# A change to a kernel

A Trainium2 kernel in Tile. Each change is traced through the code before it is run; then its result is given, and at the end why.

## The inputs

From the reference program:

~~~python
D_MODEL = 1024
BATCH = 1
SEQ = 1024
DEPTH = 1
GRID_W = 64
CTX_LEN = 256
LRU_WIDTH = 1024
LRU_HEADS = 8
LRU_HEAD_DIM = LRU_WIDTH // LRU_HEADS
LRU_C = 8.0
CONV_WIDTH = 4
CONV_PAD_LEFT = 2
CONV_PAD_RIGHT = CONV_WIDTH - 1 - CONV_PAD_LEFT
FOURIER_WIDTH = 512
FOURIER_GROUPS = 4
FOURIER_GROUP_DIM = FOURIER_WIDTH // FOURIER_GROUPS
N_BRANCHES = 2
IN_COLS = 2 * LRU_WIDTH + FOURIER_WIDTH + N_BRANCHES * D_MODEL
D_FF = 4 * D_MODEL
N_MOD = 6
EPS = 1e-6
POS_MAX_PERIOD = 10000.0
kernel_name = "hybrid_rglru_fnet_dit_block"
_drawn_inputs = setup_inputs
def setup_inputs(seed: int = 0) -> dict:
    key = jax.random.key(seed)
    ks = jax.random.split(key, 24)
    f32 = jnp.float32
    nrm = lambda k, shape, fan_in: jax.random.normal(k, shape, f32) * (fan_in ** -0.5)
    u = jax.random.uniform(ks[12], (DEPTH, 2, LRU_WIDTH), f32, minval=0.9, maxval=0.999)
    s = u ** (1.0 / LRU_C)
    lam = jnp.log(s) - jnp.log1p(-s)
    return {
        "x": jax.random.normal(ks[0], (BATCH, SEQ, D_MODEL), f32),
        "c": jax.random.normal(ks[1], (BATCH, D_MODEL), f32),
        "ctx": jax.random.normal(ks[2], (BATCH, CTX_LEN, D_MODEL), f32),
        "c_ctx": jax.random.normal(ks[3], (D_MODEL,), f32),
        "w_mod": nrm(ks[4], (DEPTH, D_MODEL, N_MOD * D_MODEL), D_MODEL),
        "b_mod": 0.01 * jax.random.normal(ks[5], (DEPTH, N_MOD * D_MODEL), f32),
        "g_mix": 1.0 + 0.05 * jax.random.normal(ks[6], (DEPTH, D_MODEL), f32),
        "w_in": nrm(ks[7], (DEPTH, D_MODEL, IN_COLS), D_MODEL),
        "conv_w": nrm(ks[8], (DEPTH, CONV_WIDTH, LRU_WIDTH), CONV_WIDTH),
        "conv_b": 0.01 * jax.random.normal(ks[9], (DEPTH, LRU_WIDTH), f32),
        "w_a": nrm(ks[10], (DEPTH, 2, LRU_HEADS, LRU_HEAD_DIM, LRU_HEAD_DIM), LRU_HEAD_DIM),
        "b_a": 0.01 * jax.random.normal(ks[11], (DEPTH, 2, LRU_WIDTH), f32),
        "w_x": nrm(ks[13], (DEPTH, 2, LRU_HEADS, LRU_HEAD_DIM, LRU_HEAD_DIM), LRU_HEAD_DIM),
        "b_x": 0.01 * jax.random.normal(ks[14], (DEPTH, 2, LRU_WIDTH), f32),
        "lam": lam,
        "w_lru_out": nrm(ks[15], (DEPTH, LRU_WIDTH, D_MODEL), LRU_WIDTH),
        "w_f_out": nrm(ks[16], (DEPTH, FOURIER_WIDTH, D_MODEL), FOURIER_WIDTH),
        "w_out": nrm(ks[17], (DEPTH, D_MODEL, D_MODEL), D_MODEL),
        "g_mlp": 1.0 + 0.05 * jax.random.normal(ks[18], (DEPTH, D_MODEL), f32),
        "w1": nrm(ks[19], (DEPTH, D_MODEL, D_FF), D_MODEL),
        "w2": nrm(ks[20], (DEPTH, D_FF, D_MODEL), D_FF),
        "g_final": 1.0 + 0.05 * jax.random.normal(ks[21], (D_MODEL,), f32),
    }
def setup_inputs(seed=0):
    import zlib
    import numpy as np
    out = dict(_drawn_inputs(seed))
    spreads = {}
    factors = {'conv_b': 4.135, 'b_a': 55.934, 'b_x': 22.208}
    for name, (base, spread) in spreads.items():
        noise = np.random.default_rng([zlib.crc32(name.encode()), seed]).standard_normal(out[name].shape)
        drawn = base * np.exp(spread * noise) if base else spread * noise
        out[name] = __import__('jax').numpy.asarray(drawn.astype(out[name].dtype))
    for name, factor in factors.items():
        out[name] = (out[name] * factor).astype(out[name].dtype)
    return out
~~~

## The kernel

This version passes the check below.

~~~python
import math
from contextlib import ExitStack, contextmanager
import numpy as np
import concourse.bass as bass
import concourse.tile as tile
from concourse import mybir
from concourse._compat import with_exitstack
from concourse.masks import make_identity
F32 = mybir.dt.float32
F32R = mybir.dt.float32r
BF16 = mybir.dt.bfloat16
I32 = mybir.dt.int32
AF = mybir.ActivationFunctionType
ALU = mybir.AluOpType
P = 128
D = 1024
T = 1024
TC = 256
TL = T + TC
KT = 8
FF = 4096
HB = 512
NK = 258
PAGE = 1032
EPS = 1e-6
PRIO = 600
GC0 = math.sqrt(2.0 / math.pi)
GC1 = GC0 * 0.044715
V_C, V_CC, V_GMIX, V_GMLP, V_CW, V_CB, V_BA, V_BX, V_LAM = 0, 8, 16, 24, 32, 64, 72, 88, 104
V_SH1, V_SC1, V_SH2, V_SC2 = 120, 128, 136, 144
NV = 152
WIN_UY, WIN_UF, WIN_GA, WIN_GB = 8, 16, 20, 28
def f32(ap):
    return ap.bitcast(F32)
@with_exitstack
def block_kernel(es: ExitStack, tc: tile.TileContext, a, out):
    nc = tc.nc
    V, S, PE = nc.vector, nc.scalar, nc.tensor
    dma = nc.sync.dma_start
    const = es.enter_context(tc.tile_pool(name="const", bufs=1))
    wp = es.enter_context(tc.tile_pool(name="wp", bufs=3))
    sm = es.enter_context(tc.tile_pool(name="sm", bufs=4))
    pg = es.enter_context(tc.tile_pool(name="pg", bufs=24))
    psum = es.enter_context(tc.tile_pool(name="psum", bufs=3, space=bass.MemoryType.PSUM))
    dram = es.enter_context(tc.tile_pool(name="dram", bufs=1, space=bass.MemoryType.DRAM))
    uid = [0]
    def nm(s):
        uid[0] += 1
        return f"{s}_{uid[0]}"
    def page(shape, dt=F32, pool=None, tag="s"):
        return (pool or pg).tile(shape, dt, tag=tag, name=nm("pg"))
    def mm_ps():
        return psum.tile([P, 1024], F32, tag="mm", name=nm("mm"))
    def sm_ps():
        return psum.tile([P, HB], F32, tag="sm", name=nm("smp"), bufs=2)
    def wr_tile():
        return wp.tile([P, 1024], F32, tag="wr", name=nm("wr"))
    def tiny(w, dt=F32):
        return sm.tile([P, 32], dt, tag="tiny", name=nm("tiny"), bufs=12)[:, 0:w]
    def split(src, hi, lo):
        return S.activation(hi, src, AF.Copy), V.tensor_tensor(lo, src, f32(hi), ALU.subtract)
    @contextmanager
    def after(*ops):
        with ExitStack() as st:
            for o in ops:
                st.enter_context(tc.issue_after(o.ins))
            yield
    class Stream:
        def __init__(self, items):
            self.items, self.raw, self.done, self.i = items, [], [], 0
        def take(self, prio=PRIO):
            if prio is not None:
                with tc.high_priority(offset=prio):
                    self.ahead()
            w = self.done[self.i]
            self.done[self.i] = None
            self.i += 1
            return w
        def ahead(self, split_to=None, load_to=None):
            while len(self.raw) < min(self.i + 4 if load_to is None else load_to, len(self.items)):
                src, shape = self.items[len(self.raw)]
                r = wr_tile()[:, 0:shape[1] * shape[2]]
                dma(r, src)
                self.raw.append(r)
            while len(self.done) < min(self.i + 3 if split_to is None else split_to, len(self.items)):
                j = len(self.done)
                r, shape = self.raw[j], self.items[j][1]
                h, l = (wp.tile([P, 1024], F32R, tag=t, name=nm(t), bufs=n)[:, 0:shape[1] * shape[2]]
                        for t, n in (("wh", 3), ("wl", 3)))
                if shape[1] == 5:
                    V.tensor_tensor(r[:, 256:512], r[:, 0:256], r[:, 256:512], ALU.add)
                    V.scalar_tensor_tensor(r[:, 0:256], r[:, 0:256], 2.0, r[:, 256:512], ALU.mult, ALU.subtract)
                split(r, h, l)
                self.done.append([t.rearrange("p (a b) -> p a b", b=shape[2]) for t in (h, l)])
    W8 = (P, KT, P)
    order = [(a["win"][WIN_UF + g], W8) for g in range(4)]
    order += [(a["win"][WIN_GA + m], W8) for m in range(KT - 1)]
    order += [(a["win"][0], W8), (a["win"][WIN_GA + KT - 1], W8)]
    for h in range(KT):
        order.append((a["wg"][h], (P, 4, P)))
        if h + 1 < KT:
            order.append((a["win"][h + 1], W8))
        order += [(a["win"][WIN_UY + h], W8), (a["wf"][h], (P, 5, P)), (a["win"][WIN_GB + h], W8)]
    order += [(a["wlo"][m], W8) for m in range(KT)]
    order += [(a["w1"][f], W8) for f in range(FF // P)]
    weights = Stream(order)
    def passes(w, x):
        return ((w[0], x[0]), (w[0], x[1]), (w[1], x[0]))
    ident = const.tile([P, P], F32, name="ident")
    make_identity(nc, ident)
    ones = const.tile([P, P], F32, name="ones")
    V.memset(ones, 1.0)
    eps = const.tile([P, 1], F32, name="eps")
    V.memset(eps, EPS)
    pv = const.tile([P, NV], F32, name="pv")
    half = const.tile([P, 48], F32, name="half")
    def col(i, t=pv):
        return t[:, i:i + 1]
    def prep_vectors():
        for r0, n in ((0, 120), (120, 32)):
            raw = wp.tile([P, 1024], F32, tag="wr", name=nm("wr"))[:, 0:P]
            dma(raw[0:n], a["vecs"][r0:r0 + n])
            ps = sm_ps()
            PE.transpose(ps[:, 0:n], raw[0:n], ident[0:n, 0:n])
            V.tensor_copy(pv[:, r0:r0 + n], ps[:, 0:n])
        t = tiny(16)
        S.activation(t, pv[:, 0:16], AF.Tanh, scale=0.5)
        V.scalar_tensor_tensor(t, t, 1.0, pv[:, 0:16], ALU.add, ALU.mult)
        V.tensor_scalar(silu, t, 0.5, None, ALU.mult)
        V.tensor_scalar(half[:, 0:32], pv[:, V_BA:V_BA + 32], 0.5, None, ALU.mult)
        t2 = tiny(16)
        V.tensor_scalar(t2[:, 0:8], pv[:, V_SC1:V_SC1 + 8], 1.0, None, ALU.add)
        V.tensor_tensor(gb[:, 0:8], t2[:, 0:8], pv[:, V_GMIX:V_GMIX + 8], ALU.mult)
        V.tensor_scalar(t2[:, 8:16], pv[:, V_SC2:V_SC2 + 8], 1.0, None, ALU.add)
        V.tensor_tensor(gb[:, 8:16], t2[:, 8:16], pv[:, V_GMLP:V_GMLP + 8], ALU.mult)
    silu = const.tile([P, 16], F32, name="silu")
    gb = const.tile([P, 16], F32, name="gb")
    lneg = const.tile([P, 16], F32, name="lneg")
    lhalf = const.tile([P, 16], F32, name="lhalf")
    def prep_lam():
        lam = pv[:, V_LAM:V_LAM + 16]
        ab, z, d, s2, acc = tiny(16), tiny(16), tiny(16), tiny(16), tiny(16)
        V.scalar_tensor_tensor(ab, lam, -1.0, lam, ALU.mult, ALU.max)
        S.activation(z, ab, AF.Exp, scale=-1.0)
        V.tensor_scalar(d, z, 2.0, None, ALU.add)
        V.reciprocal(d, d)
        V.tensor_tensor(z, z, d, ALU.mult)
        V.tensor_tensor(s2, z, z, ALU.mult)
        V.tensor_scalar(acc, s2, 1.0 / 17, 1.0 / 15, ALU.mult, ALU.add)
        for k in (13, 11, 9, 7, 5, 3, 1):
            V.tensor_tensor(acc, acc, s2, ALU.mult)
            V.tensor_scalar(acc, acc, 1.0 / k, None, ALU.add)
        V.tensor_tensor(acc, acc, z, ALU.mult)
        V.tensor_scalar(d, lam, -1.0, 0.0, ALU.mult, ALU.max)
        V.scalar_tensor_tensor(acc, acc, 2.0, d, ALU.mult, ALU.add)
        V.tensor_scalar(lneg, acc, -4.0, None, ALU.mult)
        V.tensor_scalar(lhalf, acc, -2.0, None, ALU.mult)
    def rstd(ss):
        r = tiny(ss.shape[1])
        S.activation(r, ss, AF.Sqrt, scale=1.0 / D, bias=eps)
        V.reciprocal(r, r)
        return r
    def square_sum(src, dst):
        j = sm.tile([P, 1024], BF16, tag="jk", name=nm("jk"), bufs=2)
        S.activation(j[:, 0:src.shape[1]], src, AF.Square, accum_out=dst)
    ga_d = dram.tile([KT, P, T], F32, name="ga_d")
    z_d = dram.tile([KT, P, T], F32, name="z_d")
    gt_d = dram.tile([2, D], F32, name="gt_d")
    gyb_d = dram.tile([KT, P, T], F32, name="gyb_d")
    mod = const.tile([P, 64], F32, name="mod")
    M_SH1, M_GS1, M_SHC, M_GSC, M_SH2, M_GS2 = 0, 8, 16, 24, 32, 40
    def gemv_load(kp, new):
        wm = [new([P, 2, 4 * P]) for _ in range(4)]
        for i in range(4):
            dma(wm[i], a["wm0"][kp, :, 2 * i:2 * i + 2, :])
        return wm
    def gemv_acc(wm, which, acc=None, ks=range(KT)):
        if acc is None:
            acc = sm.tile([P, 4 * P], F32, tag="acc", name=nm("acc"), bufs=2)
        for k in ks:
            sc = col(8 * which + k, silu)
            w = wm[k // 2][:, k % 2, :]
            if k == 0:
                V.tensor_scalar(acc, w, sc, None, ALU.mult)
            else:
                V.scalar_tensor_tensor(acc, w, sc, acc, ALU.mult, ALU.add)
        return acc
    def gemv_cols(kp, which, acc, ps=None):
        ps = sm_ps() if ps is None else ps
        for j in range(4):
            PE.matmul(ps[:, j:j + 1], acc[:, P * j:P * (j + 1)], ones[:, 0:1], start=True, stop=True)
        b, kt = (M_SH1, M_SHC)[which] + 2 * kp, 2 * kp
        d = mod[:, b + 8:b + 10]
        V.tensor_tensor(mod[:, b:b + 2], ps[:, 0:4:2], pv[:, V_SH1 + kt:V_SH1 + kt + 2], ALU.add)
        V.tensor_tensor(d, ps[:, 1:4:2], pv[:, V_GMIX + kt:V_GMIX + kt + 2], ALU.mult)
        V.tensor_tensor(d, d, gb[:, kt:kt + 2], ALU.add)
    class Gemvs:
        def __init__(self):
            self.order, self.k, self.acc = [1, 2, 0, 3], 0, None
        def steps(self, n, last=None):
            if self.k == KT:
                self.reduce()
            with after(*([last] if last else [])):
                for k in range(self.k, self.k + n):
                    if k == 0:
                        self.acc = wr_tile()
                    w = wr_tile()
                    dma(w, a["wm1"][k, :, self.order[0] * D:(self.order[0] + 1) * D])
                    if k == 0:
                        V.tensor_scalar(self.acc, w, col(k, silu), None, ALU.mult)
                    else:
                        V.scalar_tensor_tensor(self.acc, w, col(k, silu), self.acc, ALU.mult, ALU.add)
                    self.k = k + 1
        def reduce(self):
            c0 = self.order.pop(0)
            self.k = 0
            if c0 in (0, 3):
                self.rows(c0 // 3)
            else:
                self.cols(c0)
        def rows(self, i):
            br = wr_tile()
            dma(br, a["brow"][i].partition_broadcast(P))
            for h in range(2):
                s = slice(h * HB, (h + 1) * HB)
                ps = sm_ps()
                PE.matmul(ps, ones, self.acc[:, s], start=True, stop=True)
                V.tensor_tensor(br[:, s], br[:, s], ps, ALU.add)
            dma(gt_d[i:i + 1], br[0:1])
        def cols(self, c0):
            ps = sm_ps()
            for k in range(KT):
                PE.matmul(ps[:, k:k + 1], self.acc[:, k * P:(k + 1) * P], ones[:, 0:1], start=True, stop=True)
            if c0 == 1:
                V.tensor_tensor(mod[:, M_SH2:M_SH2 + 8], ps[:, 0:8], pv[:, V_SH2:V_SH2 + 8], ALU.add)
            else:
                d = mod[:, M_GS2:M_GS2 + 8]
                V.tensor_tensor(d, ps[:, 0:8], pv[:, V_GMLP:V_GMLP + 8], ALU.mult)
                V.tensor_tensor(d, d, gb[:, 8:16], ALU.add)
    gv = Gemvs()
    hT = [[page([P, T], F32R) for _ in range(2)] for _ in range(KT)]
    hC, ab = [], []
    a64 = const.tile([P, 2, 2, NK], F32R, tag="gt", name="a64")
    def lat_mm(ps, w, k):
        for i, (l, r) in enumerate(passes(w, hT[k])):
            for h in range(2):
                PE.matmul(ps[:, h * HB:(h + 1) * HB], l[:, k, :], r[:, h * HB:(h + 1) * HB],
                          start=k == 0 and i == 0, stop=k == KT - 1 and i == 2)
    def mm_lat(prio=PRIO):
        w = weights.take(prio)
        ps = mm_ps()
        for k in range(KT):
            lat_mm(ps, w, k)
        return ps
    with tc.tile_pool(name="xp", bufs=17, reuse_waits="tile") as xp:
        def xpage(shape, dt=F32):
            return page(shape, dt, xp, "x")
        er, ersel, ec2 = xpage([16, HB]), xpage([16, T]), xpage([P, HB])
        prep_vectors()
        for t, n in ((er, "er"), (ersel, "sel"), (ec2, "ec2")):
            dma(t, a[n])
        ers, selr = xpage([16, 2, HB], F32R), xpage([16, T], F32R)
        V.tensor_copy(selr, ersel)
        split(er, ers[:, 0], ers[:, 1])
        xs, ss, pos = [], tiny(8), []
        for i in range(KT):
            xs.append(xpage([P, D]))
            dma(xs[i], a["x"][i * P:(i + 1) * P])
        wm = [gemv_load(0, page)]
        weights.ahead(0, 3)
        wm.append(gemv_load(1, page))
        for i in range(KT):
            if i < 6:
                if i % 2 == 0:
                    ps = mm_ps()
                pos.append(ps[:, (i % 2) * HB:(i % 2 + 1) * HB])
            else:
                pos.append(sm_ps())
            for j in range(2):
                PE.matmul(pos[i], selr[:, i * P:(i + 1) * P], ers[:, j], start=j == 0, stop=j == 1)
        rs = []
        def add_pos(i):
            V.tensor_tensor(xs[i][:, 0:HB], xs[i][:, 0:HB], pos[i], ALU.add)
            V.tensor_tensor(xs[i][:, HB:D], xs[i][:, HB:D], ec2, ALU.add)
            square_sum(xs[i], ss[:, i:i + 1])
            rs.append(tiny(1))
            S.activation(rs[i], ss[:, i:i + 1], AF.Sqrt, scale=1.0 / D, bias=eps)
        def normalise(i):
            V.reciprocal(rs[i], rs[i])
            if i % 2 == 0 or i == KT - 1:
                S.activation(xs[i], xs[i], AF.Copy, scale=rs[i])
            else:
                V.tensor_scalar(xs[i], xs[i], rs[i], None, ALU.mult)
        def transposed(kt):
            pss = [sm_ps() for _ in range(2)]
            for h in range(2):
                for i in range(4):
                    PE.transpose(pss[h][:, i * P:(i + 1) * P], xs[4 * h + i][:, kt * P:(kt + 1) * P], ident)
            return pss
        def modulate(kt, pss, between=None):
            hf = xpage([P, T])
            for h in range(2):
                s = slice(h * HB, (h + 1) * HB)
                S.activation(hf[:, s], pss[h], AF.Identity, scale=col(M_GS1 + kt, mod), bias=col(M_SH1 + kt, mod))
                if between:
                    split(hf[:, s], *(t[:, s] for t in hT[kt]))
                    between(h)
            if not between:
                split(hf, *hT[kt])
        with tc.manual_schedule(engines={mybir.EngineType.PE, mybir.EngineType.DVE, mybir.EngineType.Activation}):
            S.activation(tiny(1), eps, AF.Sqrt)
            for i in range(KT):
                add_pos(i)
                if i > 1:
                    normalise(i - 2)
            acc = gemv_acc(wm[0], 0, None, range(2))
            normalise(KT - 2)
            gemv_acc(wm[0], 0, acc, range(2, 5))
            normalise(KT - 1)
            gemv_acc(wm[0], 0, acc, range(5, 8))
            pt = transposed(0)
            weights.ahead(1, 3)
            weights.ahead(2, 3)
            gemv_cols(0, 0, acc, mm_ps())
            acc = gemv_acc(wm[1], 0, None, (0, 1))
            modulate(0, pt, lambda h: gemv_acc(wm[1], 0, acc, (2,)) if h == 0 else None)
            pt = transposed(1)
            weights.ahead(3, 3)
            gemv_acc(wm[1], 0, acc, range(3, 6))
            modulate(1, pt)
            gemv_acc(wm[1], 0, acc, range(6, 8))
            wuf = list(weights.done)
            psf = [mm_ps() for _ in range(3)]
            def uf_mm(kt, gs=range(3)):
                for g in gs:
                    lat_mm(psf[g], wuf[g], kt)
            uf_mm(0)
            uf_mm(1, (0, 1))
            for kt in range(2, KT):
                if kt % 2 == 0:
                    gemv_cols(kt // 2, 0, acc)
                    if kt < 6:
                        wm.append(gemv_load(kt // 2 + 1, page))
                        acc = gemv_acc(wm[kt // 2 + 1], 0, None, range(4))
                pt = transposed(kt)
                if kt == 2:
                    uf_mm(1, (2,))
                modulate(kt, pt)
                if kt % 2 == 0 and kt < 6:
                    gemv_acc(wm[kt // 2 + 1], 0, acc, range(4, 8))
                if kt == KT - 1:
                    for _ in range(3):
                        weights.take(0)
                if kt > 2:
                    uf_mm(kt - 1)
            uf_mm(KT - 1)
        def merge_gate(m, new=xpage):
            ps = mm_lat()
            g = new([P, T])
            S.activation(g, ps, AF.Tanh, scale=0.5)
            dma(ga_d[m], g)
        dcs = sm.tile([P, 130], F32, tag="dcs", name="dcs", bufs=1)
        dma(dcs, a["dcs"])
        dch = sm.tile([P, 130], F32R, tag="dch", name="dch", bufs=1)
        dcl = sm.tile([P, 130], F32R, tag="dcl", name="dcl", bufs=1)
        split(dcs, dch, dcl)
        tab = []
        def load_tab(i):
            r = page([P, 2, 2, NK], F32, xp, "x")
            dma(r, a["tab"][i])
            h, l = page([P, 2, 2, NK], F32R, xp, "x"), page([P, 2, 2, NK], F32R, xp, "x")
            split(r, h, l)
            tab.append((h, l, r))
        e256 = sm.tile([P, 2, 2], F32, tag="e256", name="e256", bufs=1)
        pq = [[page([P, 4, 256], F32R, xp, "x") for _ in range(2)] for _ in range(2)]
        p64 = sm.tile([P, 4, 4], F32, tag="p64", name="p64", bufs=1)
        def fourier_in(psu):
            u = xpage([P, T])
            S.activation(u, psu, AF.Copy)
            return u
        def fold(g, u):
            e, o, f = (page([P, T], F32, xp, "x") for _ in range(3))
            V.tensor_tensor(e[:, 1:512], u[:, 1:512], u[:, 1023:512:-1], ALU.add)
            V.tensor_copy(e[:, 0:1], u[:, 0:1])
            V.tensor_copy(e[:, 512:513], u[:, 512:513])
            V.tensor_tensor(o[:, 1:512], u[:, 1:512], u[:, 1023:512:-1], ALU.subtract)
            V.tensor_tensor(f[:, 0:256], e[:, 0:256], e[:, 512:256:-1], ALU.add)
            V.tensor_tensor(f[:, 256:512], e[:, 0:256], e[:, 512:256:-1], ALU.subtract)
            V.memset(f[:, 512:513], 0.0)
            V.tensor_tensor(f[:, 513:768], o[:, 1:256], o[:, 511:256:-1], ALU.subtract)
            V.tensor_tensor(f[:, 768:1023], o[:, 1:256], o[:, 511:256:-1], ALU.add)
            V.tensor_copy(f[:, 1023:1024], o[:, 256:257])
            V.tensor_copy(e256[:, g // 2, g % 2:g % 2 + 1], e[:, 256:257])
            fh, fl = page([P, T], F32R, xp, "x"), page([P, T], F32R, xp, "x")
            split(f, fh, fl)
            return fh, fl
        def channels(g, fh, fl):
            ps = mm_ps()
            for q in range(8):
                n0, n1 = (0, 66) if q < 4 else (66, 130)
                o0 = 66 * q if q < 4 else HB + 64 * (q - 4)
                for i, (l, r) in enumerate(passes((fh, fl), (dch, dcl))):
                    PE.matmul(ps[:, o0:o0 + n1 - n0], l[:, q * P:(q + 1) * P], r[:, n0:n1],
                              start=i == 0, stop=i == 2)
            for s, (o0, n) in enumerate(((0, 66), (HB, 64))):
                src = ps[:, o0:o0 + 4 * n].rearrange("p (q j) -> p q j", j=n)
                hi, lo = (t[:, :, 64 * g:64 * g + 64] for t in pq[s])
                S.activation(hi, src[:, :, 0:64], AF.Copy)
                V.tensor_tensor(lo, src[:, :, 0:64], f32(hi), ALU.subtract)
                if s == 0:
                    V.tensor_copy(p64[:, :, g:g + 1], src[:, :, 64:65])
        def load_ctx():
            sc_ = tiny(2)
            for i in range(2):
                xt = xpage([P, D])
                dma(xt, a["ctx"][i * P:(i + 1) * P])
                square_sum(xt, sc_[:, i:i + 1])
                xcn.append(xt)
            r = rstd(sc_)
            for i in range(2):
                S.activation(xcn[i], xcn[i], AF.Copy, scale=r[:, i:i + 1])
        def ctx_in(kt):
            ps = sm_ps()
            for i in range(2):
                PE.transpose(ps[:, i * P:(i + 1) * P], xcn[i][:, kt * P:(kt + 1) * P], ident)
            hf = sm.tile([P, TC], F32, tag="jk", name=nm("hfc"), bufs=2)
            S.activation(hf, ps[:, 0:TC], AF.Identity, scale=col(M_GSC + kt, mod), bias=col(M_SHC + kt, mod))
            split(hf, hC[kt // 4][0][:, kt % 4, :], hC[kt // 4][1][:, kt % 4, :])
        xcn = []
        us = [fourier_in(p) for p in psf]
        us.append(fourier_in(mm_lat()))
        load_ctx()
        hC += [[page([P, 4, TC], F32R) for _ in range(2)] for _ in range(2)]
        for g in range(4):
            f = fold(g, us[g])
            merge_gate(g)
            channels(g, *f)
        for i in range(2):
            load_tab(i)
        alt = xpage([P, NK])
        dma(alt, a["alt"].partition_broadcast(P))
        for kt in range(0, KT, 2):
            gemv_cols(kt // 2, 1, gemv_acc(gemv_load(kt // 2, page), 1))
            for k in (kt, kt + 1):
                ctx_in(k)
            if kt < 6:
                merge_gate(4 + kt // 2)
        ab += [page([P, 2, 2, NK], F32R) for _ in range(4)]
        pse = sm_ps()
        for g2 in range(2):
            PE.matmul(pse[64 * g2:64 * g2 + 64, 0:2], dcs[:, 0:64], e256[:, :, g2], start=True, stop=True)
        PE.matmul(pse[0:4, 2:3], e256.rearrange("p a b -> p (a b)"), dcs[:, 64:65], start=True, stop=True)
        es256 = sm.tile([P, 3], F32, tag="es256", name="es256", bufs=1)
        V.tensor_copy(es256[:, 0:2], pse[:, 0:2])
        V.tensor_copy(es256[0:4, 2:3], pse[0:4, 2:3])
        ps = mm_ps()
        for par in range(2):
            for q in range(2):
                PE.matmul(ps[0:4, par * HB:par * HB + NK], p64[:, 2 * par + q, :], tab[0][2][:, par, q, :],
                          start=q == 0, stop=q == 1)
        af = xpage([P, 2, NK])
        V.memset(af, 0.0)
        V.scalar_tensor_tensor(af[0:4, 0, :], alt[0:4], es256[0:4, 2:3], ps[0:4, 0:NK], ALU.mult, ALU.add)
        V.tensor_copy(af[0:4, 1, :], ps[0:4, HB:HB + NK])
        split(af, a64[:, 0], a64[:, 1])
        for s in range(2):
            for ct in range(2):
                ps = mm_ps()
                for par in range(2):
                    n = 0
                    for q in range(2):
                        w = [t[:, 2 * par + q, ct * P:(ct + 1) * P] for t in pq[s]]
                        x = [t[:, par, q, :] for t in tab[s][0:2]]
                        for l, r in passes(w, x):
                            PE.matmul(ps[:, par * HB:par * HB + NK], l, r, start=n == 0, stop=n == 5)
                            n += 1
                af = page([P, 2, NK], F32, xp, "x")
                if s == 0:
                    V.scalar_tensor_tensor(af[:, 0, :], alt, es256[:, ct:ct + 1], ps[:, 0:NK], ALU.mult, ALU.add)
                else:
                    S.activation(af[:, 0, :], ps[:, 0:NK], AF.Copy)
                S.activation(af[:, 1, :], ps[:, HB:HB + NK], AF.Copy)
                t = ab[2 * s + ct]
                split(af, t[:, 0], t[:, 1])
    prep_lam()
    with tc.tile_pool(name="lp", bufs=14, reuse_waits="tile") as lp:
        def lt(dt=F32, n=TL):
            return lp.tile([P, TL], dt, tag="l", name=nm("l"))[:, 0:n]
        def conv(hd):
            w = weights.take()
            ps, pc = mm_ps(), sm_ps()
            for k in range(KT):
                lat_mm(ps, w, k)
                for i, (l, r) in enumerate(passes(w, hC[k // 4])):
                    PE.matmul(pc[:, 0:TC], l[:, k, :], r[:, k % 4, :],
                              start=k == 0 and i == 0, stop=k == KT - 1 and i == 2)
            with tc.high_priority(offset=150):
                return conv_out(hd, ps, pc)
        def conv_out(hd, ps, pc):
            xc = lt()
            for src, o0, n in ((ps, 0, T), (pc, T, TC)):
                dst = xc[:, o0:o0 + n]
                S.activation(dst, src[:, 0:n], AF.Identity, scale=col(V_CW + 16 + hd), bias=col(V_CB + hd))
                for k, d0, d1, s0 in ((0, 2, n, 0), (1, 1, n, 0), (3, 0, n - 1, 1)):
                    V.scalar_tensor_tensor(dst[:, d0:d1], src[:, s0:s0 + d1 - d0], col(V_CW + 8 * k + hd),
                                           dst[:, d0:d1], ALU.mult, ALU.add)
            xh, xl = lt(F32R), lt(F32R)
            split(xc, xh, xl)
            return xc, xh, xl
        def gates(hd, xc, xh, xl):
            w = weights.take()
            tt = []
            for j in range(4):
                wj = [t[:, j, :] for t in w]
                ps, pc = mm_ps(), sm_ps()
                for i, (l, r) in enumerate(passes(wj, (xh, xl))):
                    for h in range(2):
                        PE.matmul(ps[:, h * HB:(h + 1) * HB], l, r[:, h * HB:(h + 1) * HB], start=i == 0, stop=i == 2)
                    PE.matmul(pc[:, 0:TC], l, r[:, T:TL], start=i == 0, stop=i == 2)
                d, kind = j // 2, j % 2
                t = lt()
                b = col(16 * kind + 8 * d + hd, half)
                S.activation(t[:, 0:T], ps, AF.Tanh, scale=0.5, bias=b)
                S.activation(t[:, T:TL], pc[:, 0:TC], AF.Tanh, scale=0.5, bias=b)
                tt.append(t)
            hs, st = [], []
            for d in range(2):
                tr, ti = tt[2 * d], tt[2 * d + 1]
                q = lt()
                i = 8 * d + hd
                S.activation(q, tr, AF.Tanh, scale=col(i, lhalf), bias=col(i, lhalf))
                S.activation(tr, tr, AF.Exp, scale=col(i, lneg), bias=col(i, lneg))
                V.scalar_tensor_tensor(q, tr, 1.0, q, ALU.add, ALU.mult)
                S.activation(tr, q, AF.Copy, bias=1.0)
                V.scalar_tensor_tensor(q, q, 2.0, q, ALU.add, ALU.mult)
                V.scalar_tensor_tensor(ti, ti, 1.0, xc, ALU.add, ALU.mult)
                st.append((tr, ti, q))
            for d in range(2):
                q = st[d][2]
                S.activation(q, q, AF.Sqrt, scale=-0.25)
            for d in range(2):
                tr, ti, q = st[d]
                V.tensor_tensor(ti, ti, q, ALU.mult)
                if d == 0:
                    V.tensor_tensor_scan(q[:, T:TL], tr[:, T:TL], ti[:, T:TL], 0.0, ALU.mult, ALU.add)
                    V.tensor_tensor_scan(q[:, 0:T], tr[:, 0:T], ti[:, 0:T], q[:, TL - 1:TL], ALU.mult, ALU.add)
                else:
                    rv = lambda t, lo, hi: t[:, lo:hi][:, ::-1]
                    V.tensor_tensor_scan(rv(q, T, TL), rv(tr, T, TL), rv(ti, T, TL), 0.0, ALU.mult, ALU.add)
                    V.tensor_tensor_scan(rv(q, 0, T), rv(tr, 0, T), rv(ti, 0, T), q[:, T:T + 1], ALU.mult, ALU.add)
                hs.append(q)
            y = hs[0][:, 0:T]
            return y, V.tensor_tensor(y, y, hs[1][:, 0:T], ALU.add)
        def gelu_out(hd, y):
            ps = mm_lat(PRIO if hd + 1 < KT else None)
            t = lt(n=T)
            S.activation(t, ps, AF.Square, scale=math.sqrt(GC1))
            V.scalar_tensor_tensor(t, t, GC0, ps, ALU.add, ALU.mult)
            S.activation(t, t, AF.Tanh)
            V.scalar_tensor_tensor(t, t, 1.0, ps, ALU.add, ALU.mult)
            V.scalar_tensor_tensor(t, t, 0.5, y, ALU.mult, ALU.mult)
            if hd + 1 < KT:
                dma(z_d[hd], t)
            return t
        def fourier_out(m):
            prio = PRIO if m + 1 < KT else None
            if prio is None:
                with tc.high_priority(offset=PRIO):
                    weights.ahead(weights.i + 2)
            w5 = weights.take(prio)
            uv = []
            for s in range(2):
                ps = mm_ps()
                for par in range(2):
                    o = ps[:, par * HB:par * HB + NK]
                    n = 0
                    for ct in range(2):
                        t = ab[2 * s + ct]
                        w = [x[:, 2 * (1 - s) + ct, :] for x in w5]
                        for l, r in passes(w, (t[:, 0, par, :], t[:, 1, par, :])):
                            PE.matmul(o, l, r, start=n == 0, stop=s == 1 and n == 5)
                            n += 1
                    if s == 0:
                        w = [x[:, 4, :] for x in w5]
                        for i, (l, r) in enumerate(passes(w, (a64[:, 0, par, :], a64[:, 1, par, :]))):
                            PE.matmul(o, l, r, start=False, stop=i == 2)
                uv.append(ps)
            U, W = uv
            yb = lt(n=T)
            lo, hi = (slice(0, 513, 2), slice(1, 512, 2)), (slice(1022, 513, -2), slice(1023, 512, -2))
            ulo, uhi = (slice(0, 257), slice(HB, HB + 256)), (slice(1, 256), slice(HB, HB + 256))
            for p in range(2):
              with tc.high_priority(offset=150):
                S.activation(yb[:, lo[p]], U[:, ulo[p]], AF.Copy)
                S.activation(yb[:, hi[p]], U[:, uhi[p]], AF.Copy)
            for p in range(2):
              with tc.high_priority(offset=150):
                V.tensor_tensor(yb[:, lo[p]], yb[:, lo[p]], W[:, ulo[p]], ALU.subtract)
                V.tensor_tensor(yb[:, hi[p]], yb[:, hi[p]], W[:, uhi[p]], ALU.add)
            ps = mm_lat(prio)
            if prio is None:
                weights.ahead()
            g = lt(n=T)
            S.activation(g, ps, AF.Tanh, scale=0.5)
            V.scalar_tensor_tensor(yb, g, 1.0, yb, ALU.add, ALU.mult)
            dma(gyb_d[m], yb)
        def load_z(k):
            hi, lo = page([P, T], F32R), page([P, T], F32R)
            r = wr_tile()
            dma(r, z_d[k])
            split(r, hi, lo)
            return hi, lo
        z = []
        cur = conv(0)
        merge_gate(KT - 1, lambda shape: lt(n=T))
        for hd in range(KT):
            y, last = gates(hd, *cur)
            if hd + 1 < KT:
                cur = conv(hd + 1)
            else:
                z += [load_z(k) for k in range(2)]
            t = gelu_out(hd, y)
            gv.steps(4, last)
            fourier_out(hd)
        z += [load_z(k) for k in range(2, 4)]
        hi, lo = page([P, T], F32R), page([P, T], F32R)
        split(t, hi, lo)
        zlast = (hi, lo)
    with tc.tile_pool(name="yp", bufs=17, reuse_waits="tile") as yp:
        def ypage(shape, dt=F32):
            return page(shape, dt, yp, "y")
        z += [load_z(k) for k in range(4, KT - 1)]
        z.append(zlast)
        gv.steps(0)
        gt = const.tile([P, D], F32, tag="gt", name="gt1")
        dma(gt, gt_d[0].partition_broadcast(P))
        def load_split(src, hi, lo, gate=None):
            r = wr_tile()[:, 0:src.shape[1]]
            dma(r, src)
            if gate is not None:
                V.tensor_tensor(r, r, gate, ALU.mult)
            split(r, hi, lo)
        def load_wo(dh, k):
            s = slice(dh * HB, (dh + 1) * HB)
            t = (page if dh else ypage)([P, 2, HB], F32R)
            load_split(a["w_out"][k * P:(k + 1) * P, s], t[:, 0], t[:, 1])
            return t
        merged, wo = [], [[], []]
        def merge_mm(ps, w, k0, k1):
            for k in range(k0, k1):
                for i, (l, r) in enumerate(passes(w, z[k])):
                    for h in range(2):
                        PE.matmul(ps[:, h * HB:(h + 1) * HB], l[:, k, :], r[:, h * HB:(h + 1) * HB],
                                  start=k == 0 and i == 0, stop=k == KT - 1 and i == 2)
        def merge_out(m, ps):
            gm, gy = (wp.tile([P, T], F32, tag="wr", name=nm("wr")) for _ in range(2))
            dma(gm, ga_d[m])
            dma(gy, gyb_d[m])
            V.scalar_tensor_tensor(gm, gm, 1.0, ps, ALU.add, ALU.mult)
            V.tensor_tensor(gy, gy, gm, ALU.add)
            pool = page if m < 4 else ypage
            hi, lo = pool([P, T], F32R), pool([P, T], F32R)
            S.activation(hi, gy, AF.Copy, scale=0.5)
            V.scalar_tensor_tensor(lo, gy, 0.5, f32(hi), ALU.mult, ALU.subtract)
            merged.append((hi, lo))
        pss, ws = [mm_ps() for _ in range(2)], [weights.take() for _ in range(2)]
        for k0, k1 in ((0, 4), (4, 8)):
            for ps, w in zip(pss, ws):
                merge_mm(ps, w, k0, k1)
        for m in range(KT):
            if m >= 2:
                pss.append(mm_ps())
                merge_mm(pss[m], weights.take(), 0, KT)
            merge_out(m, pss[m])
            if m >= 4:
                wo[0] += [load_wo(0, 2 * (m - 4) + k) for k in range(2)]
        x2 = [page([P, D]) for _ in range(KT)]
        h2 = [[None] * KT for _ in range(2)]
        ss2 = tiny(8)
        xn = [None] * KT
        def norm_tile(i):
            square_sum(x2[i], ss2[:, i:i + 1])
            r = rstd(ss2[:, i:i + 1])
            xn[i] = ypage([P, D])
            V.tensor_scalar(xn[i], x2[i], r, None, ALU.mult)
        def norm_half(h):
            for kt in range(KT):
                ps = sm_ps()
                for i in range(4):
                    PE.transpose(ps[:, i * P:(i + 1) * P], xn[4 * h + i][:, kt * P:(kt + 1) * P], ident)
                hf = sm.tile([P, HB], F32, tag="jk", name=nm("hf"), bufs=2)
                if kt % 2:
                    V.tensor_scalar(hf, ps, col(M_GS2 + kt, mod), col(M_SH2 + kt, mod), ALU.mult, ALU.add)
                else:
                    S.activation(hf, ps, AF.Identity, scale=col(M_GS2 + kt, mod), bias=col(M_SH2 + kt, mod))
                t = (page if h else ypage)([P, 2, HB], F32R)
                split(hf, t[:, 0], t[:, 1])
                h2[h][kt] = t
        def out_mm(ps, dh, i, k0, k1):
            for k in range(k0, k1):
                m = [t[:, i * P:(i + 1) * P] for t in merged[k]]
                for j, (l, r) in enumerate(passes(m, (wo[dh][k][:, 0], wo[dh][k][:, 1]))):
                    PE.matmul(ps, l, r, start=k == 0 and j == 0, stop=k == KT - 1 and j == 2)
        for i in range(KT):
            dma(x2[i], a["x"][i * P:(i + 1) * P])
        for dh in range(2):
            s = slice(dh * HB, (dh + 1) * HB)
            pss = []
            def out_ps():
                t = mm_ps()
                pss.extend([t[:, 0:HB], t[:, HB:2 * HB]])
            if dh == 0:
                out_ps()
                for k0, k1 in ((0, 7), (7, 8)):
                    for i in range(2):
                        out_mm(pss[i], dh, i, k0, k1)
            for i in range(KT):
                if i >= len(pss):
                    out_ps()
                if dh or i >= 2:
                    out_mm(pss[i], dh, i, 0, KT)
                g = sm.tile([P, HB], F32, tag="jk", name=nm("g"), bufs=2)
                if dh == 0:
                    pos = page([P, D])
                    dma(pos, a["pos"][i * P:(i + 1) * P])
                    V.tensor_tensor(x2[i], x2[i], pos, ALU.add)
                    if i >= 2:
                        wo[1].append(load_wo(1, i - 2))
                    if i == KT - 1:
                        wo[1] += [load_wo(1, k) for k in (6, 7)]
                with tc.high_priority(offset=150 if dh else 0):
                    V.tensor_tensor(g, pss[i], gt[:, s], ALU.mult)
                    V.tensor_tensor(x2[i][:, s], x2[i][:, s], g, ALU.add)
                if dh == 1:
                    norm_tile(i)
                    if i == 3:
                        norm_half(0)
        norm_half(1)
        gt2 = const.tile([P, D], F32, tag="gt", name="gt2")
        dma(gt2, gt_d[1].partition_broadcast(P))
        def ff1(ps, w, h):
            for k in range(KT):
                for i, (l, r) in enumerate(passes(w, (h2[h][k][:, 0], h2[h][k][:, 1]))):
                    PE.matmul(ps[:, h * HB:(h + 1) * HB], l[:, k, :], r,
                              start=k == 0 and i == 0, stop=k == KT - 1 and i == 2)
        def act(ps):
            r = ypage([P, T])
            S.activation(r, ps, AF.Relu)
            hi, lo = ypage([P, T], F32R), ypage([P, T], F32R)
            S.activation(hi, r, AF.Square)
            V.tensor_tensor(r, r, r, ALU.mult)
            V.tensor_tensor(lo, r, f32(hi), ALU.subtract)
            return hi, lo
        def load_w2(f):
            hi, lo = page([P, D], F32R), page([P, D], F32R)
            load_split(a["w2"][f * P:(f + 1) * P], hi, lo, gt2)
            return hi, lo
        def ff2(ps, i, f0, f1, hs=(0, 1)):
            for f in range(f0, f1):
                l2 = [t[:, i * P:(i + 1) * P] for t in av[f]]
                for j, (l, r) in enumerate(passes(l2, wv[f])):
                    for h in hs:
                        PE.matmul(ps[:, h * HB:(h + 1) * HB], l, r[:, h * HB:(h + 1) * HB],
                                  start=f == 0 and j == 0, stop=f == CH - 1 and j == 2)
        def finish(i):
            square_sum(x2[i], ssf[:, i:i + 1])
            r = rstd(ssf[:, i:i + 1])
            V.scalar_tensor_tensor(x2[i], x2[i], r, gfin, ALU.mult, ALU.mult)
            dma(out[i * P:(i + 1) * P], x2[i])
        CH = 4
        NC = FF // P // CH
        ssf = tiny(8)
        for c in range(NC):
            av, wv = [], []
            if c == 0:
                ws, pss = [weights.take() for _ in range(3)], [mm_ps() for _ in range(3)]
                for h in range(2):
                    for w, ps in zip(ws, pss):
                        ff1(ps, w, h)
                for j, ps in enumerate(pss):
                    av.append(act(ps))
                    wv.append(load_w2(j))
            for f in range(len(av), CH):
                w, ps = weights.take(), mm_ps()
                for h in range(2):
                    ff1(ps, w, h)
                av.append(act(ps))
                wv.append(load_w2(c * CH + f))
            pss = [mm_ps() for _ in range(2)]
            for f0, f1 in ((0, CH - 1), (CH - 1, CH)):
                for i in range(2):
                    ff2(pss[i], i, f0, f1)
            if c == NC - 1:
                gfin = wp.tile([P, D], F32, tag="wr", name="gfin")
                dma(gfin, a["g_final"].partition_broadcast(P))
            for i in range(KT):
                if i >= 2:
                    pss.append(mm_ps())
                    for hs in ((0,), (1,)) if c == NC - 1 and i == KT - 1 else ((0, 1),):
                        ff2(pss[i], i, 0, CH, hs)
                if c < NC - 1 or i < KT - 1:
                    V.tensor_tensor(x2[i], x2[i], pss[i], ALU.add)
                if c == NC - 1 and i:
                    finish(i - 1)
        i = KT - 1
        hs = (slice(0, HB), slice(HB, D))
        xg = wp.tile([P, 1024], F32, tag="wr", name=nm("wr"))
        st = tiny(2)
        for h, s in enumerate(hs):
            V.tensor_tensor(x2[i][:, s], x2[i][:, s], pss[i][:, s], ALU.add)
            square_sum(x2[i][:, s], st[:, h:h + 1])
            V.tensor_tensor(xg[:, s], x2[i][:, s], gfin[:, s], ALU.mult)
        V.tensor_tensor(ssf[:, i:i + 1], st[:, 0:1], st[:, 1:2], ALU.add)
        r = rstd(ssf[:, i:i + 1])
        V.tensor_scalar(xg[:, hs[0]], xg[:, hs[0]], r, None, ALU.mult)
        S.activation(xg[:, hs[1]], xg[:, hs[1]], AF.Copy, scale=r)
        for s in hs:
            dma(out[i * P:(i + 1) * P, s], xg[:, s])
def _sincos(pos, dim):
    half = dim // 2
    freqs = np.exp(np.float32(-math.log(10000.0)) * np.arange(half, dtype=np.float32) / np.float32(half))
    ang = pos.astype(np.float32)[:, None] * freqs[None, :].astype(np.float32)
    return np.concatenate([np.sin(ang), np.cos(ang)], axis=-1).astype(np.float32)
def _tables():
    c = {}
    c["er"] = _sincos(np.arange(16), 512)
    ec = _sincos(np.arange(64), 512)
    c["pos"] = np.concatenate([np.repeat(c["er"], 64, 0), np.tile(ec, (16, 1))], 1)
    c["ec2"] = np.concatenate([ec, ec], 0)
    sel = np.zeros((16, T), np.float32)
    sel[np.arange(T) // 64, np.arange(T)] = 1.0
    c["sel"] = sel
    ch = np.arange(128)[:, None]
    dcs = np.zeros((128, 130))
    dcs[:, 0:65] = np.cos(2 * np.pi * ((ch * np.arange(65)[None]) % 128) / 128)
    dcs[:, 66:130] = np.sin(2 * np.pi * ((ch * np.arange(64)[None]) % 128) / 128)
    c["dcs"] = dcs.astype(np.float32)
    norm = 1.0 / math.sqrt(T * 128)
    t0 = np.arange(256)[:, None]
    ke, ko = np.arange(257)[None], np.arange(256)[None]
    tab = np.zeros((4, 256, NK))
    tab[0, :, 0:257] = np.cos(2 * np.pi * ((t0 * ke) % 512) / 512)
    tab[1, :, 0:256] = np.cos(2 * np.pi * ((t0 * (2 * ko + 1)) % 1024) / 1024)
    tab[2, :, 0:257] = np.sin(2 * np.pi * ((t0 * ke) % 512) / 512)
    tab[3, :, 0:256] = np.sin(2 * np.pi * (((t0 + 1) * (2 * ko + 1)) % 1024) / 1024)
    tab = (tab * norm).astype(np.float32).reshape(2, 2, 2, 128, NK)
    c["tab"] = np.ascontiguousarray(tab.transpose(0, 3, 1, 2, 4))
    alt = np.zeros(NK)
    alt[0:257] = norm * (1 - 2 * (np.arange(257) % 2))
    c["alt"] = alt.astype(np.float32)
    return c
def _pages(w):
    k, n = w.shape
    return w.reshape(k // P, P, n // P, P).transpose(2, 1, 0, 3)
def _arrays(i):
    r = {k: np.asarray(v) for k, v in i.items()}
    d = {"x": r["x"][0], "ctx": r["ctx"][0], "w_out": r["w_out"][0], "w2": r["w2"][0], "g_final": r["g_final"]}
    bm = r["b_mod"][0].reshape(6, KT, P)
    rows = lambda v: np.asarray(v).reshape(-1, P)
    d["vecs"] = np.concatenate([
        rows(r["c"]), rows(r["c_ctx"]), rows(r["g_mix"]), rows(r["g_mlp"]), rows(r["conv_w"]), rows(r["conv_b"]),
        rows(r["b_a"]), rows(r["b_x"]), rows(r["lam"]), bm[0], bm[1], bm[3], bm[4]], 0)
    d["win"] = _pages(r["w_in"][0])
    d["wlo"] = _pages(r["w_lru_out"][0])
    d["w1"] = _pages(r["w1"][0])
    wa, wx = r["w_a"][0], r["w_x"][0]
    d["wg"] = np.stack([wa[0], wx[0], wa[1], wx[1]], 0).transpose(1, 2, 0, 3)
    wm = r["w_mod"][0]
    w0 = wm[:, 0:2 * D].reshape(KT, P, 2, KT // 2, 2, P)
    d["wm0"] = w0.transpose(3, 1, 0, 4, 2, 5).reshape(KT // 2, P, KT, 4 * P)
    d["wm1"] = wm[:, 2 * D:].reshape(KT, P, 4 * D)
    d["brow"] = np.stack([bm[2].reshape(D), bm[5].reshape(D)], 0)
    wf = r["w_f_out"][0].reshape(4, P, D)
    wl = wf[:, 0:64]
    wr = np.concatenate([np.zeros_like(wf[:, 0:1]), wf[:, :64:-1]], 1)
    m = np.zeros((KT, P, 5, P), wf.dtype)
    for s, w in enumerate((wl, wr)):
        w = w.reshape(2, P, KT, P)
        m[:, :, 2 * s:2 * s + 2, :] = w.transpose(2, 1, 0, 3)
    m[:, 0:4, 4, :] = wf[:, 64].reshape(4, KT, P).transpose(1, 0, 2)
    d["wf"] = m
    d.update(_tables())
    return {k: np.ascontiguousarray(v) for k, v in d.items()}
def kernel(**inputs):
    import concourse.bacc as bacc
    from concourse.bass_utils import run_bass_kernel_spmd
    nc = bacc.Bacc("TRN2", target_bir_lowering=False, num_devices=1, dynamic_dma_scratch_size=2048)
    arrays = _arrays(inputs)
    feed, aps = {}, {}
    for n, v in arrays.items():
        feed[f"in_{n}"] = v
        aps[n] = nc.dram_tensor(f"in_{n}", v.shape, mybir.dt.from_np(v.dtype), kind="ExternalInput").ap()
    out = nc.dram_tensor("out", (T, D), F32, kind="ExternalOutput").ap()
    with tile.TileContext(nc) as tc:
        block_kernel(tc, aps, out)
    res = run_bass_kernel_spmd(nc, [feed], core_ids=[0])
    return np.asarray(res.results[0]["out"]).reshape(1, T, D)
~~~

## The check

Each version is built for the chip and then run in the instruction-level simulator with its race detector on. The run must end, and the outputs must be finite and agree with the reference within bounds. A version can fail by a data race, a semaphore race, a deadlock, NaN or inf, wrong values, a read of memory that it has not written, or a refusal by the build. The simulator fills memory that was never written with NaN and refuses most reads of bytes that still belong to an earlier tile. Tile gives a tile its slot at its first write; tiles of one tag take their slots in the order in which the code first writes them, while other ready work may be reordered; a deadlock over slots is found when the kernel is built.

## Change 1, to the kernel above

~~~diff
--- before.py
+++ after.py
@@ -38,7 +38,7 @@
     V, S, PE = nc.vector, nc.scalar, nc.tensor
     dma = nc.sync.dma_start
     const = es.enter_context(tc.tile_pool(name="const", bufs=1))
-    wp = es.enter_context(tc.tile_pool(name="wp", bufs=3))
+    wp = es.enter_context(tc.tile_pool(name="wp", bufs=4))
     sm = es.enter_context(tc.tile_pool(name="sm", bufs=4))
     pg = es.enter_context(tc.tile_pool(name="pg", bufs=24))
     psum = es.enter_context(tc.tile_pool(name="psum", bufs=3, space=bass.MemoryType.PSUM))
@@ -169,6 +169,7 @@
     gyb_d = dram.tile([KT, P, T], F32, name="gyb_d")
     mod = const.tile([P, 64], F32, name="mod")
     M_SH1, M_GS1, M_SHC, M_GSC, M_SH2, M_GS2 = 0, 8, 16, 24, 32, 40
+    gacc, nacc = const.tile([P, D], F32, name="gacc"), [0]
     def gemv_load(kp, new):
         wm = [new([P, 2, 4 * P]) for _ in range(4)]
         for i in range(4):
@@ -176,7 +177,8 @@
         return wm
     def gemv_acc(wm, which, acc=None, ks=range(KT)):
         if acc is None:
-            acc = sm.tile([P, 4 * P], F32, tag="acc", name=nm("acc"), bufs=2)
+            acc = gacc[:, 4 * P * (nacc[0] % 2):4 * P * (nacc[0] % 2 + 1)]
+            nacc[0] += 1
         for k in ks:
             sc = col(8 * which + k, silu)
             w = wm[k // 2][:, k % 2, :]
@@ -196,14 +198,12 @@
         V.tensor_tensor(d, d, gb[:, kt:kt + 2], ALU.add)
     class Gemvs:
         def __init__(self):
-            self.order, self.k, self.acc = [1, 2, 0, 3], 0, None
+            self.order, self.k, self.acc = [1, 2, 0, 3], 0, gacc
         def steps(self, n, last=None):
             if self.k == KT:
                 self.reduce()
             with after(*([last] if last else [])):
                 for k in range(self.k, self.k + n):
-                    if k == 0:
-                        self.acc = wr_tile()
                     w = wr_tile()
                     dma(w, a["wm1"][k, :, self.order[0] * D:(self.order[0] + 1) * D])
                     if k == 0:
@@ -252,7 +252,7 @@
         for k in range(KT):
             lat_mm(ps, w, k)
         return ps
-    with tc.tile_pool(name="xp", bufs=17, reuse_waits="tile") as xp:
+    with tc.tile_pool(name="xp", bufs=16, reuse_waits="tile") as xp:
         def xpage(shape, dt=F32):
             return page(shape, dt, xp, "x")
         er, ersel, ec2 = xpage([16, HB]), xpage([16, T]), xpage([P, HB])
@@ -485,7 +485,7 @@
     prep_lam()
     with tc.tile_pool(name="lp", bufs=14, reuse_waits="tile") as lp:
         def lt(dt=F32, n=TL):
-            return lp.tile([P, TL], dt, tag="l", name=nm("l"))[:, 0:n]
+            return lp.tile([P, n], dt, tag="l" if n == TL else "t", name=nm("l"), bufs=10 if n == TL else 4)
         def conv(hd):
             w = weights.take()
             ps, pc = mm_ps(), sm_ps()
@@ -626,7 +626,7 @@
         hi, lo = page([P, T], F32R), page([P, T], F32R)
         split(t, hi, lo)
         zlast = (hi, lo)
-    with tc.tile_pool(name="yp", bufs=17, reuse_waits="tile") as yp:
+    with tc.tile_pool(name="yp", bufs=16, reuse_waits="tile") as yp:
         def ypage(shape, dt=F32):
             return page(shape, dt, yp, "y")
         z += [load_z(k) for k in range(4, KT - 1)]
~~~

### Trace

1. Hunks in order.
- `wp` default `bufs` 3→4. This touches tag "wr" only, since "wh" and "wl" pass `bufs` 3.
- `gacc` [P,1024] F32 in `const`, plus the counter `nacc`.
- `gemv_acc` takes alternate halves of `gacc`; the "acc" tag of `sm` (2 × 2048 B) goes.
- `Gemvs` uses `gacc` whole, with no "wr" tile for `self.acc`.
- `xp` 17→16 slots.
- `lt` has two tags: "l" with 10 slots of 1280 words, and "t" with 4 slots of 1024 words.
- `yp` 17→16 slots.

2. Space, in bytes per partition. "wr" grows by 4096. `gacc` adds 4096 and "acc" gives back 4096. `lp` was 14·5120 = 71680 and is now 10·5120 + 4·4096 = 67584, so 4096 less. `xp` loses 4128 and `yp` loses 4096. The three phases change by -32, 0 and 0, so the space that held before still holds.

3. Is `gacc` ever overwritten while still read? Inside the manual schedule the accumulators are number 0 (half 0), 1 (half 1), 2 at `kt` = 2 (half 0) and 3 at `kt` = 4 (half 1). `gemv_cols(kt // 2, 0, acc)` reads the old one before `acc = gemv_acc(...)` starts the next. The context batch is numbers 4 to 7, each read at once by `gemv_cols`. All accesses name one tile, so Tile orders the rewrite after the matmul reads. The first operation of each round writes with `tensor_scalar`, so no unwritten byte is read.

4. `Gemvs`: heads 0 and 1 do k = 0..3 and 4..7. Head 2 meets `if self.k == KT: self.reduce()`, whose matmuls read `self.acc` before k = 0 rewrites it. Heads 4 and 6 repeat this, and the final `steps(0)` reduces the fourth round. The order list is popped as before. The write at k = 0 waits for earlier PE reads only, so no cycle forms here. The fourth "wr" slot and the missing long-lived accumulator only loosen that tag.

5. Do `lt` tiles work where slices stood? `split` calls `f32(hi)`, a `bitcast`; `split(hf, *hT[kt])` already passes whole tiles to it. Widths match: conv, gates and q use 1280; the gelu t, `yb`, g and the merge gate use 1024.

6. Tag "l" with 10 slots: each head writes xc, xh, xl, four tt and two q, nine in all. At the last tt the live ones are xc, xh, xl and four tt = 7. At the second q they are xc, four tt and two q = 7. At `conv(hd + 1)` they are y plus three = 4. This fits. Tag "t": one gate tile, then t, yb, g per head. Head 7 keeps t for the last split with yb and g beside it, three in four. This fits too.

7. `xp` with 16. Start: er, ersel, ec2, selr, ers and eight xs = 13. Then eight xs plus hf pages. At `fold(0)`: four us, two xcn, e and o with f = 9; later fh and fl, with the gate page at most 12. `fold(1)`: three us, two xcn, four pq, five fold tiles, one gate = 15 at the very most. After that: four pq, two xcn, six table pages, alt and a gate = 14. It fits.

8. `yp` with 16, merge phase. `pool = page if m < 4 else ypage` gives four pairs = 8, and `wo[0]` has 8 ypages. Total 16, exactly full at the last `load_wo(0, 7)`. The next ypage is xn[0] in `dh` = 1, after `wo[0]` has died.

9. Norm phase: merged 8, xn[0..3] 4, h2[0] 8 would be 20, above both 16 and 17. Does it stop? h2[0][4] waits. `out_mm` for i = 4..7 needs no ypage: its PSUM tiles (4,5) and (6,7) fit beside (2,3), since (0,1) is already free. Its last matmul frees the eight merged pages. No `g` of a later row is needed for that. So this wait ends, at 16 as at 17. xn[4] waits in the same way for the merged pages and gets them.

10. Feed-forward, chunk 0. Which ypages are live? `t = (page if h else ypage)([P, 2, HB], F32R)` puts h2[0], eight tiles, in `yp`, and `ff1` reads them in every chunk up to the last, c = 7. merged, wo[0] and xn are dead. `act` takes `r`, then `hi` and `lo`. Three acts keep av[0..2] = 6 tiles, so 14 are held.

11. f = 3: `r` makes 15, `hi` makes 16. Then `V.tensor_tensor(lo, r, f32(hi), ALU.subtract)` is the first write of `lo` and reads `r` and `hi`, so neither can be released before it. `lo` is the 17th tile: 8 + 6 + 1 + 1 + 1 = 17. The pool has 16.

12. Can one of the 16 be freed some other way? h2[0] is needed by `ff1` in chunks 1 to 7, and those acts' ypages come after this `lo` in the tag. av[0..2] are released only after `ff2` has used them for i = 0..7. `ff2` starts with `for f0, f1 in ((0, CH - 1), (CH - 1, CH))`. pss[0] and pss[1] can take f = 0..2, but closing them needs av[3], whose `lo` is stuck. With three "mm" slots, pss[0], pss[1] and the tile of i = 2 fill PSUM. Their `V.tensor_tensor(x2[i], x2[i], pss[i], ALU.add)` waits for f = 3, so i = 3 gets no bank and av[0] keeps readers outstanding. `r` waits for `lo` itself. The ring closes: `lo` needs a slot, every slot needs `lo`.

13. Could reordering escape it? Priorities cannot move a reader of `lo` before its write, nor drop h2[0] before the last chunk. The wait is independent of timing, unlike that of step 9.

14. Weighing: steps 2 to 9 give no space fault, no race and no wrong value. Step 12 is certain on every schedule, and is met when the slots are laid out at build time. The forecast is a slot deadlock in `yp`, at the fourth `act` of chunk 0.

Verdict before the run: it deadlocks (chance of passing: 3 in 100).

### Result

The version deadlocked.

~~~text
DeadlockException: Deadlock detected!
Tile pg_927_6508 (needed by I-6513, InstActivation from kernel.py::61) is waiting for a slot of tag 's' of pool 'pg' (bufs=24); all of that tag's slots are held by pg_742_5222, pg_743_5223, pg_744_5224, pg_745_5225, pg_746_5226, pg_747_5227, pg_748_5228, pg_749_5229, pg_849_5886, pg_852_5896, pg_855_5906, pg_858_5916, pg_861_5926, pg_864_5936, pg_867_5946, pg_870_5956, pg_887_6134, pg_888_6135, pg_893_6148, pg_894_6149, pg_899_6162, pg_900_6163, pg_909_6231, pg_910_6232.
Tile wh_931_6517 (needed by I-6519, InstActivation from kernel.py::61) is waiting for a slot of tag 'wh' of pool 'wp' (bufs=3); all of that tag's slots are held by wh_879_5976, wh_903_6171, wh_921_6448.
Tile wr_940_6584 (needed by I-6585, InstDMACopy from kernel.py::83) is waiting for a slot of tag 'wr' of pool 'wp' (bufs=4); all of that tag's slots are held by wr_920_6446, wr_929_6510, wr_930_6515, wr_939_6579.
Tile pg_908_6227 (needed by I-6230, InstTensorTensor from kernel.py::752) is waiting for a slot of tag 'y' of pool 'yp' (bufs=16); all of that tag's slots are held by pg_807_5668, pg_810_5678, pg_813_5688, pg_816_5698, pg_819_5708, pg_822_5718, pg_825_5728, pg_828_5738, pg_885_6129, pg_886_6130, pg_891_6143, pg_892_6144, pg_897_6157, pg_898_6158, pg_906_6224, pg_907_6226.
Tile mm_915_6316 (needed by I-6317, InstMatmult from kernel.py::763) is waiting for a slot of tag 'mm' of pool 'psum' (bufs=3); all of that tag's slots are held by mm_912_6238, mm_913_6239, mm_914_6290.
If the tiles on a line above must be live at the same time, raise bufs= for their tag or give some of them another tag.
  line 894, in kernel: with tile.TileContext(nc) as tc:
~~~

## Trying a fix

Steps 10 to 12 found it: pg_908 is the `lo` that waits in `yp` (bufs=16) behind the eight `h2[0]` tiles, six `av` tiles, pg_906 (`r`) and pg_907 (`hi`); mm_915 is the PSUM side. The `yp` 17→16 hunk set it off, so `act` must hold one ypage less.

~~~diff
--- before.py
+++ after.py
@@ -745,5 +745,5 @@
                               start=k == 0 and i == 0, stop=k == KT - 1 and i == 2)
         def act(ps):
-            r = ypage([P, T])
+            r = wr_tile()
             S.activation(r, ps, AF.Relu)
             hi, lo = ypage([P, T], F32R), ypage([P, T], F32R)
~~~

With `r` in tag "wr", `yp` needs 8 + 8 = 16 tiles, exactly its slots, and no pool grows. The new risk is a ring through "wr". At each `act`, only one streamed weight page there awaits a split written later; the other holders await `ff1` or the previous chunk's `ff2`, neither of which needs a later "wr" tile. `r` itself ends at `lo`, whose slot comes from the previous `ff2`. A pass is likely. Chance of passing: 91 in 100.

The patched version passed the check.

The pass confirms that `yp` lacked one slot and that the remaining tiles fit in 16. It cures the deadlock of the build; the check ran in the simulator, not on a chip. The forecast's "whose slot comes from the previous `ff2`" fails in chunk 0, where earlier phases' tiles free it. The same holds for the "wr" holders said to await the previous chunk's `ff2`: in chunk 0 the pages that their splits write come from earlier phases. `bufs=17` for `yp` takes back a hunk, and with the other hunks kept it does not fit in SBUF.

## Why change 1 failed

A tag needs a slot for every one of its tiles that must be live when its next tile is first written, including the sources of that tag which the write reads, and one more for the next tile itself. This follows from Tile giving a slot at the first write, and releasing one only after the tile's last access, read or write. Before the change `yp` had 17 slots, exactly the peak of the fourth `act`, so `lo` found one.

On a chip. The build stops while the instructions are being ordered, so no program exists and nothing reaches a chip.

The trace in hindsight. Step 12 decided it, on the count of step 11. The recounts of step 8 (8 + 8 = 16) and step 9 (8 + 4 + 8 = 20, with `h2[0][4]` first to wait) hold. The failing run settles that ordering got past the "x" and "l" tags and the waits of step 9, since none of them is in the message and the tiles that wait there come from the feed-forward. The values from `gacc` were not run in that version; the patched version keeps those lines and passed, as it does with the 16 slots of `xp` and the two tags of `lp`. No hunk was tested alone.

To carry over. When a pool loses a slot, count the live tiles of its tag at every peak of each phase, including the output tile whose first write still reads its sources. Include tiles kept for later loop trips, such as `h2[0]` here. A short-lived source may go to another tag that has room for it, if no ring of waits closes through that tag, directly or by way of other tags.
